# A change to a kernel

A Trainium2 kernel in Tile for eight cores. Each change is traced through the code before it is run; then its result is given, and at the end why.

## The inputs

From the reference program:

~~~python
D_MODEL = 1024
BATCH = 1
SEQ = 1024
DEPTH = 2
N_MIXERS = 2
N_LRU = (DEPTH + 1) // 2
N_FOX = DEPTH // 2
D_RNN = D_MODEL
LRU_BLOCKS = 16
LRU_BLOCK_DIM = D_RNN // LRU_BLOCKS
CONV_WIDTH = 4
LRU_C = 8.0
N_HEADS = 16
HEAD_DIM = D_MODEL // N_HEADS
Q_BLOCK = 128
D_FF = 4 * D_MODEL
EPS = 1e-6
NEG_INF = -1e30
kernel_name = "hawk_fox_interleaved_trunk"
_drawn_inputs = setup_float32
def setup_float32(seed: int = 0) -> dict:
    key = jax.random.key(0)
    ks = jax.random.split(key, 20)
    f32 = jnp.float32
    nrm = lambda k, shape, fan_in: jax.random.normal(k, shape, f32) * (fan_in ** -0.5)
    a0 = jax.random.uniform(ks[12], (N_LRU, D_RNN), f32, minval=0.9, maxval=0.999)
    return {
        "x": jax.random.normal(ks[0], (BATCH, SEQ, D_MODEL), f32),
        "mix_norm": 1.0 + 0.02 * jax.random.normal(ks[1], (DEPTH, D_MODEL), f32),
        "mlp_norm": 1.0 + 0.02 * jax.random.normal(ks[2], (DEPTH, D_MODEL), f32),
        "mlp_w1": nrm(ks[3], (DEPTH, D_MODEL, D_FF), D_MODEL),
        "mlp_w2": nrm(ks[4], (DEPTH, D_FF, D_MODEL), D_FF),
        "lru_w_in": nrm(ks[5], (N_LRU, D_MODEL, 2 * D_RNN), D_MODEL),
        "lru_conv_w": nrm(ks[6], (N_LRU, CONV_WIDTH, D_RNN), CONV_WIDTH),
        "lru_conv_b": 0.02 * jax.random.normal(ks[7], (N_LRU, D_RNN), f32),
        "lru_w_r": nrm(ks[8], (N_LRU, LRU_BLOCKS, LRU_BLOCK_DIM, LRU_BLOCK_DIM), LRU_BLOCK_DIM),
        "lru_b_r": 0.1 * jax.random.normal(ks[9], (N_LRU, LRU_BLOCKS, LRU_BLOCK_DIM), f32),
        "lru_w_i": nrm(ks[10], (N_LRU, LRU_BLOCKS, LRU_BLOCK_DIM, LRU_BLOCK_DIM), LRU_BLOCK_DIM),
        "lru_b_i": 0.1 * jax.random.normal(ks[11], (N_LRU, LRU_BLOCKS, LRU_BLOCK_DIM), f32),
        "lru_lambda": jnp.log(a0) - jnp.log1p(-a0),
        "lru_w_out": nrm(ks[13], (N_LRU, D_RNN, D_MODEL), D_RNN),
        "fox_w_in": nrm(ks[14], (N_FOX, D_MODEL, 3 * D_MODEL + N_HEADS), D_MODEL),
        "fox_b_f": jax.random.uniform(ks[15], (N_FOX, N_HEADS), f32, minval=1.0, maxval=6.0),
        "fox_q_gain": 1.0 + 0.02 * jax.random.normal(ks[16], (N_FOX, HEAD_DIM), f32),
        "fox_k_gain": 1.0 + 0.02 * jax.random.normal(ks[17], (N_FOX, HEAD_DIM), f32),
        "fox_w_out": nrm(ks[18], (N_FOX, D_MODEL, D_MODEL), D_MODEL),
    }
def setup_float32(seed=0):
    import zlib
    import numpy as np
    out = dict(_drawn_inputs(seed))
    spreads = {}
    factors = {'mix_norm': 4.195,
     'lru_b_r': 5.683,
     'lru_b_i': 3.745,
     'fox_q_gain': 8.0,
     'fox_k_gain': 8.0,
     'mlp_norm': 3.873}
    for name, (base, spread) in spreads.items():
        noise = np.random.default_rng([zlib.crc32(name.encode()), seed]).standard_normal(out[name].shape)
        drawn = base * np.exp(spread * noise) if base else spread * noise
        out[name] = __import__('jax').numpy.asarray(drawn.astype(out[name].dtype))
    for name, factor in factors.items():
        out[name] = (out[name] * factor).astype(out[name].dtype)
    return out
def setup_inputs():
    return {k: jnp.asarray(v).astype(jnp.bfloat16) for k, v in setup_float32(0).items()}
~~~

## The kernel

This version passes the check below. Lines that stand in the diff are not repeated here, as marked.

~~~python
import numpy as np
import ml_dtypes
import concourse.bass as bass
import concourse.tile as tile
from concourse import mybir
BF = mybir.dt.bfloat16
F32 = mybir.dt.float32
AF = mybir.ActivationFunctionType
OP = mybir.AluOpType
AX = mybir.AxisListType
P = 128
S = 1024
CHUNKS = ((0, 256), (256, 768), (768, 1024))
ALL8 = ("core_a", "core_b", "hbm")
GROUPS = [list(range(8))]
def input_shard_spec():
    return {
        "x": (None, None, ALL8),
        "mix_norm": (None, ALL8),
        "mlp_norm": (None, ALL8),
        "mlp_w1": (None, None, ALL8),
        "mlp_w2": (None, ALL8, None),
        "lru_conv_w": (None, None, ALL8),
        "lru_conv_b": (None, ALL8),
        "lru_w_r": (None, ALL8, None, None),
        "lru_b_r": (None, ALL8, None),
        "lru_w_i": (None, ALL8, None, None),
        "lru_b_i": (None, ALL8, None),
        "lru_lambda": (None, ALL8),
        "lru_w_out": (None, None, ALL8),
        "fox_b_f": (None, ALL8),
        "fox_w_out": (None, None, ALL8),
    }
def _consts():
    i = np.arange(P)
    ident = np.eye(P)
    blk = (i[:, None] // 64 == i[None, :] // 64).astype(np.float64)
    msk = np.where(i[None, :] > i[:, None], -1e30, 0.0)
    c = np.concatenate([ident, blk, msk], 1).astype(ml_dtypes.bfloat16)
    u = (i[:, None] <= i[None, :]).astype(np.float32)
    return c, u
def kernel(tc: tile.TileContext, ins: dict, outs: list) -> None:
    nc = tc.nc
    PE, V, A, G = nc.tensor, nc.vector, nc.scalar, nc.gpsimd
    out = outs[0][0]
    cdat, udat = _consts()
    cdram = nc.inline_tensor(cdat, name="cconst")
    udram = nc.inline_tensor(udat, name="uconst")
    x = ins["x"][0]
    with (
# ... lines 51 to 61 stand in the diff
            nc.sync.dma_start(out=xr[:, a:e, :], in_=xsrc[:, a:e, :])
        cc_t = wp.tile([P, 3 * P], BF, name="cc_t")
        nc.scalar.dma_start(out=cc_t[:], in_=cdram[:, :])
        ident, blkones, msk = cc_t[:, 0:P], cc_t[:, P:2 * P], cc_t[:, 2 * P:3 * P]
        vr0 = wp.tile([4, P], BF, name="vr0")
        G.dma_start(out=vr0[0:2, :], in_=ins["mix_norm"][:, :])
        G.dma_start(out=vr0[2:4, :], in_=ins["mlp_norm"][:, :])
        pid_s = nc.sync.partition_id()
        w_in = wp.tile([P, 8, 2, P], BF, name="w_in")
        wi = ins["lru_w_in"][0].rearrange("(k p) c -> p k c", p=P)
        nc.sync.dma_start(out=w_in[:, :, 1, :], in_=wi[:, :, bass.ds(pid_s * P + 1024, P)])
        nc.sync.dma_start(out=w_in[:, :, 0, :], in_=wi[:, :, bass.ds(pid_s * P, P)])
        vrow = wp.tile([32, P], BF, name="vrow")
        V.memset(vrow[:], 0.0)
        nc.sync.dma_start(out=vrow[0:4, :], in_=ins["lru_conv_w"][0])
        nc.sync.dma_start(out=vrow[4:5, :], in_=ins["lru_conv_b"][:, :])
        nc.sync.dma_start(out=vrow[5:6, :], in_=ins["lru_b_r"].rearrange("a b c -> a (b c)"))
        nc.sync.dma_start(out=vrow[6:7, :], in_=ins["lru_b_i"].rearrange("a b c -> a (b c)"))
        nc.sync.dma_start(out=vrow[7:8, :], in_=ins["lru_lambda"][:, :])
        for t in range(2):
            nc.sync.dma_start(out=vrow[8:9, t * 64:t * 64 + 64], in_=ins["fox_q_gain"][:, :])
            nc.sync.dma_start(out=vrow[9:10, t * 64:t * 64 + 64], in_=ins["fox_k_gain"][:, :])
        wri = wp.tile([P, 2, P], BF, name="wri")
        V.memset(wri[:], 0.0)
        for j, nm in enumerate(["lru_w_r", "lru_w_i"]):
            for t in range(2):
                G.dma_start(out=wri[t * 64:t * 64 + 64, j, t * 64:t * 64 + 64], in_=ins[nm][0, t])
        ut = wp.tile([P, P], F32, name="ut")
        bfb = wp.tile([P, 2], BF, name="bfb")
        lw_out = wp.tile([P, 8, P], BF, name="lw_out")
        w1 = [wp.tile([P, 8, 512], BF, name=f"w1_{l}") for l in range(2)]
        w2 = [wp.tile([P, 4, 1024], BF, name=f"w2_{l}") for l in range(2)]
        fq = wp.tile([P, 8, 2, P], BF, name="fq")
        fv = wp.tile([P, 8, 130], BF, name="fv")
        fw_out = wp.tile([P, 8, P], BF, name="fw_out")
        ut = wp.tile([P, P], F32, name="ut")
        bfb = wp.tile([P, 2], BF, name="bfb")
# ... lines 99 to 115 stand in the diff
            ld(ut[:], udram[:, :])
            ld(bfb[:], ins["fox_b_f"][0:1, :].to_broadcast((P, 2)))
# ... lines 118 to 132 stand in the diff
        V.memset(onec[:], 1.0)
        onesb = wp.tile([P, P], BF, name="onesb")
        V.memset(onesb[:], 1.0)
        onesf = wp.tile([P, P], F32, name="onesf")
        V.memset(onesf[:], 1.0)
        meanb = wp.tile([8, P], BF, name="meanb")
        V.memset(meanb[:], 2.0 ** -10)
        col = wp.tile([P, 16], F32, name="col")
        dcol = wp.tile([P, 8], F32, name="dcol")
        gcol = wp.tile([P, 4], F32, name="gcol")
        diag = wp.tile([P, 4, P], BF, name="diag")
        def cl(i):
            return col[:, i:i + 1]
        g_mix, g_mlp = [gcol[:, i:i + 1] for i in (0, 1)], [gcol[:, i:i + 1] for i in (2, 3)]
        convb = cl(4)
        br2, bi2, gq, gk = (dcol[:, i:i + 1] for i in range(4))
        Lh, nLh, L1 = (dcol[:, i:i + 1] for i in (5, 6, 7))
        def softplus_neg(dst, src, shape):
            n1 = ap.tile(shape, F32, tag="sp1", name="sp1")
            n2 = ap.tile(shape, F32, tag="sp2", name="sp2")
            V.tensor_scalar(out=n1[:], in0=src, scalar1=-1.0, scalar2=None, op0=OP.mult)
            V.tensor_tensor(out=n1[:], in0=n1[:], in1=src, op=OP.min)
            A.activation(out=n1[:], in_=n1[:], func=AF.Exp)
            A.activation(out=n1[:], in_=n1[:], func=AF.Ln, bias=onec[:])
            V.tensor_scalar(out=n2[:], in0=src, scalar1=0.0, scalar2=None, op0=OP.min)
            V.tensor_tensor(out=dst, in0=n1[:], in1=n2[:], op=OP.subtract)
        def params0():
            cps = mm_ps([P, 4], BF)
            PE.transpose(out=cps[:], in_=vr0[:], identity=ident[0:4, 0:4])
            V.tensor_copy(out=gcol[:], in_=cps[:])
        def params1():
            cps = mm_ps([P, 32], BF)
            PE.transpose(out=cps[:], in_=vrow[:], identity=ident[0:32, 0:32])
            V.tensor_copy(out=col[:], in_=cps[:, 0:16])
            for k in range(4):
                V.tensor_scalar(out=diag[:, k, :], in0=ident, scalar1=cl(k), scalar2=None, op0=OP.mult)
            V.tensor_scalar(out=dcol[:, 0:2], in0=col[:, 5:7], scalar1=0.5, scalar2=None, op0=OP.mult)
            V.tensor_scalar(out=dcol[:, 2:3], in0=cl(8), scalar1=125.0, scalar2=None, op0=OP.mult)
            V.tensor_scalar(out=dcol[:, 3:4], in0=cl(9), scalar1=1000.0, scalar2=None, op0=OP.mult)
            softplus_neg(dcol[:, 4:5], cl(7), [P, 1])
            V.tensor_scalar(out=dcol[:, 5:6], in0=dcol[:, 4:5], scalar1=-4.0, scalar2=None, op0=OP.mult)
            V.tensor_scalar(out=dcol[:, 6:7], in0=dcol[:, 4:5], scalar1=4.0, scalar2=None, op0=OP.mult)
            V.tensor_scalar(out=dcol[:, 7:8], in0=dcol[:, 4:5], scalar1=-8.0, scalar2=None, op0=OP.mult)
        bufY = bp.tile([P, 8, S], BF, name="bufY")
        bufX = bp.tile([P, 8, S], BF, name="bufX")
        bufG = bp.tile([P, 8, 8, P], BF, name="bufG")
        ssb = [bp.tile([8, S], BF, name=f"ssb{i}") for i in range(4)]
        res = bp.tile([P, S], F32, name="res")
        xb = bp.tile([P, 3 + S], BF, name="xb")
        hs = bp.tile([P, S], F32, name="hs")
        qA = bp.tile([P, S], BF, name="qA")
        qB = bp.tile([P, S], BF, name="qB")
        kA = bp.tile([P, S], BF, name="kA")
        kB = bp.tile([P, S], BF, name="kB")
# ... lines 187 to 207 stand in the diff
        ) as cc:
            sem_i = [0]
            def send(dst, src, acquire, **pat):
                sem = cc.sems[sem_i[0]]
                sem_i[0] += 1
                inc = cc.remote_dma_broadcast_einops(dst, src, remote_sem=sem, **pat)
                cc.wait_inc(sem, inc, acquire=[acquire])
            def allgather(buf, src, c):
                send(buf[:, :, csl(c)], src, buf[:, :, csl(c)], repeat="R p f -> S p R f")
            def send_xg(c, g):
                W = width(c)
# ... lines 219 to 228 stand in the diff
                PE.matmul(ps[:, 0:W], lhsT=onesb[:, 0:1], rhs=sq[:, 0:W], start=True, stop=True)
# ... lines 230 to 235 stand in the diff
                PE.matmul(pb[:, 0:W], lhsT=onesb[0:8, :], rhs=ssb[i][:, csl(c)], start=True, stop=True)
                r = ft()
                A.activation(out=r[:, 0:W], in_=pb[:, 0:W], func=AF.Ln, scale=1.0 / 1024, bias=epsc[:])
# ... lines 239 to 268 stand in the diff
                    PE.matmul(pb[:], lhsT=onesb[0:8, :], rhs=ssb[0][:, sl], start=True, stop=True)
                    A.activation(out=rb0[:, sl], in_=pb[:], func=AF.Ln, scale=1.0 / 1024, bias=epsc[:])
                    A.activation(out=rb0[:, sl], in_=rb0[:, sl], func=AF.Exp, scale=-0.5)
# ... lines 272 to 346 stand in the diff
                                      start=m == 0, stop=m == 3)
                    if (s0 // n) % 2:
# ... lines 349 to 355 stand in the diff
                ps = mm_ps()
                for R in range(8):
                    PE.matmul(ps[:, 0:W], lhsT=ident, rhs=bufY[:, R, csl(c)], start=R == 0, stop=R == 7)
                V.tensor_tensor(out=ps[:, 0:W], in0=ps[:, 0:W], in1=r2, op=OP.mult)
# ... lines 360 to 367 stand in the diff
                nb, b0 = W // P, a0 // P
                pcol = mm_ps([P, 4])
                for j in range(nb):
# ... lines 371 to 378 stand in the diff
                    b = b0 + j
                    ps = mm_ps([P, 130])
                    for k in range(8):
                        PE.matmul(ps[:], lhsT=bufX[:, k, b * P:(b + 1) * P], rhs=fv[:, k, :], start=k == 0, stop=k == 7)
                    V.scalar_tensor_tensor(out=fl[:, :, j], in0=ps[:, P:P + 2], scalar=rc[:, j:j + 1],
                                           in1=bfb[:], op0=OP.mult, op1=OP.add)
                    V.tensor_scalar(out=vt[:, b, :].rearrange("p (t c) -> p t c", t=2)[:, :, 0:64],
                                    in0=ps[:, 0:P].rearrange("p (t c) -> p t c", t=2),
# ... lines 387 to 398 stand in the diff
                    rr = ft()[:, 0:W]
                    A.activation(out=rr, in_=p2[:, 0:W], func=AF.Ln, bias=epsc[:])
                    A.activation(out=rr, in_=rr, func=AF.Exp, scale=-0.5)
                    for t, lo in ((tA, 0), (tB, 64)):
# ... lines 403 to 408 stand in the diff
                pcum = mm_ps([P, 2, nb])
                PE.matmul(pcum[:], lhsT=ut[:], rhs=lf[:], start=True, stop=False)
                PE.matmul(pcum[:], lhsT=onesf[:], rhs=lfp[:, :, b0:b0 + nb], start=False, stop=True)
                csp = ap.tile([P, 2, nb, 4], BF, tag="csp", name="csp")
                cr = ap.tile([P, 2, nb], F32, tag="cr", name="cr")
                V.memset(csp[:, :, :, 0], 1.0)
                V.tensor_copy(out=csp[:, :, :, 1], in_=pcum[:])
                V.tensor_tensor(out=cr[:], in0=pcum[:], in1=csp[:, :, :, 1], op=OP.subtract)
# ... lines 417 to 422 stand in the diff
                        PE.transpose(out=pa[lo:lo + 4, j * P:(j + 1) * P], in_=csp[:, t, j, :], identity=ident)
                V.tensor_copy(out=kA[64:68, csl(c)], in_=pa[64:68, 0:W])
# ... lines 425 to 430 stand in the diff
                nb, b0 = W // P, a0 // P
                npc = (e0 + 511) // 512
# ... lines 433 to 440 stand in the diff
                        for pc, c0 in enumerate(range(0, n, 512)):
                            c1 = min(c0 + 512, n)
                            s = mm_ps()
                            d1 = min(c1, n - P)
                            if d1 > c0:
                                PE.matmul(s[:, 0:d1 - c0], lhsT=ql, rhs=k[0:K, c0:d1], start=True, stop=True)
                            if c1 == n:
                                sd = s[:, d1 - c0:n - c0]
                                PE.matmul(sd, lhsT=ql, rhs=k[0:K, n - P:n], start=True, stop=False)
# ... lines 450 to 469 stand in the diff
                    dg = kb >= b0
                    d0 = off + P if dg else off
                    for hp in range(0, 2, pair):
                        st = mm_ps([P, pair, W])
                        pT = ap.tile([P, pair, W], BF, tag="pT", bufs=4, name="pT")
                        for i, (q, k, K, lo, t) in enumerate(heads[hp:hp + pair]):
                            kk = k[0:K, kb * P:(kb + 1) * P]
                            if dg:
                                PE.matmul(st[:, i, off:off + P], lhsT=kk, rhs=q[0:K, q0:q0 + P], start=True, stop=False)
                                PE.matmul(st[:, i, off:off + P], lhsT=msk, rhs=ident, start=False, stop=True)
# ... lines 480 to 517 stand in the diff
                lambda c: mix1_in(c),
                lambda c: fox_qkv(c),
                lambda c: attn(c),
                lambda c: proj(c, fw_out, g_mlp[1], 3),
# ... lines 522 to 530 stand in the diff
~~~

## The check

Each version is built for the chip and then run in the instruction-level simulator with its race detector on. The run must end, and the outputs must be finite and agree with the reference within bounds. A version can fail by a data race, a semaphore race, a deadlock, NaN or inf, wrong values, a read of memory that it has not written, or a refusal by the build. The simulator fills memory that was never written with NaN and refuses most reads of bytes that still belong to an earlier tile. Tile gives a tile its slot at its first write; tiles of one tag take their slots in the order in which the code first writes them, while other ready work may be reordered; a deadlock over slots is found when the kernel is built.

## Change 1, to the kernel above

~~~diff
--- before.py
+++ after.py
@@ -51,11 +51,11 @@
         tc.sbuf_pool(name="w", bufs=1) as wp,
         tc.sbuf_pool(name="big", bufs=1) as bp,
         tc.sbuf_pool(name="act", bufs=2) as ap,
-        tc.psum_pool(name="ps", bufs=6) as pp,
+        tc.psum_pool(name="ps", bufs=4) as pp,
         tc.psum_pool(name="ps2", bufs=1) as pp2,
     ):
-        def mm_ps(shape=None, dt=F32):
-            return pp.tile(shape or [P, 512], dt, tag="mm", name="mm")
+        def mm_ps(shape=None, dt=F32, tag="mm"):
+            return pp.tile(shape or [P, 512], dt, tag=tag, name="mm", bufs=2 if tag == "mlp" else 4)
         xr = bp.tile([P, 8, P], BF, name="xr")
         xsrc = x.rearrange("(b p) c -> p b c", p=P)
         for (a, e) in ((0, 2), (2, 8)):
@@ -99,17 +99,24 @@
         fw = ins["fox_w_in"][0].rearrange("(k p) c -> p k c", p=P)
         def ld(dst, src):
             nc.sync.dma_start(out=dst, in_=src)
+        def gate(ap_):
+            G.memset(ap_, 0.0)
         def load_lw():
+            gate(lw_out[0:1, 0, 0:1])
             ld(lw_out[:], ins["lru_w_out"][0].rearrange("(k p) c -> p k c", p=P))
         def load_w1(l):
             src = ins["mlp_w1"][l].rearrange("(k p) c -> p k c", p=P)
+            gate(w1[l][0:1, :, 0:1])
             for k in range(0, 8, 2):
                 ld(w1[l][:, k:k + 2, :], src[:, k:k + 2, :])
         def load_w2(l):
             src = ins["mlp_w2"][l].rearrange("(k p) c -> p k c", p=P)
+            gate(w2[l][0:1, :, 0:1])
             for k in range(4):
                 ld(w2[l][:, k, :], src[:, k, :])
         def load_fox():
+            gate(fv[0:1, 0, 0:1])
+            gate(fq[0:1, 0, :, 0:1])
             ld(fv[:, :, 0:P], fw[:, :, bass.ds(pid_s * P + 2048, P)])
             with nc.allow_non_contiguous_dma(reason="two forget columns"):
                 ld(fv[:, :, P:P + 2], fw[:, :, bass.ds(pid_s * 2 + 3072, 2)])
@@ -118,15 +125,17 @@
             for j in range(2):
                 ld(fq[:, :, j, :], fw[:, :, bass.ds(pid_s * P + 1024 * j, P)])
         def load_fw():
+            gate(fw_out[0:1, 0, 0:1])
             ld(fw_out[:], ins["fox_w_out"][0].rearrange("(k p) c -> p k c", p=P))
-        gates = {("lru", 0): [load_lw, lambda: load_w1(0)], ("lru", 1): [lambda: load_w2(0)],
-                 ("mlp0", 0): [load_fox], ("mlp0", 1): [load_fw, lambda: load_w1(1)],
-                 ("qkv", 0): [lambda: load_w2(1)]}
-        def gate_loads(key, inst):
+        gates = {("prep", 0): [load_lw, lambda: load_w1(0)], ("lru", 0): [lambda: load_w2(0)],
+                 ("proj1", 0): [load_fox], ("mlp0", 0): [load_fw, lambda: load_w1(1)],
+                 ("mix", 0): [lambda: load_w2(1)]}
+        def gate_loads(key):
             for f in gates.pop(key, []):
-                with tc.issue_after(inst.ins):
-                    f()
+                f()
         A.preload_act_table_set("natural_log_exp_and_others")
+        zt = wp.tile([P, 512], BF, name="zt")
+        V.memset(zt[:], 0.0)
         epsc = wp.tile([P, 1], F32, name="epsc")
         V.memset(epsc[:], 1e-6)
         onec = wp.tile([P, 1], F32, name="onec")
@@ -187,21 +196,25 @@
         vt = bp.tile([P, 8, 384], BF, name="vt")
         lfp = bp.tile([P, 2, 9], F32, name="lfp")
         def zero_init():
+            V.memset(lfp[:, :, 0:1], 0.0)
             V.memset(xb[:, 0:3], 0.0)
-            G.memset(vt[:], 1.0)
             for t in (qB, kB):
-                G.memset(t[0:64, :], 0.0)
+                V.memset(t[0:64, :], 0.0)
                 V.memset(t[0:4, :], 1.0)
             for t in (qA, kA):
+                V.memset(t[64:128, :], 0.0)
                 V.memset(t[64:68, :], 1.0)
-            V.memset(lfp[:, :, 0:1], 0.0)
+        def zero_init2():
+            G.memset(vt[:], 1.0)
+        def mmt(n, W):
+            return n * W * 0.263 / 512
         def csl(c):
             return slice(*CHUNKS[c])
         def width(c):
             return CHUNKS[c][1] - CHUNKS[c][0]
         def ft():
-            return ap.tile([P, 512], F32, tag="f", bufs=8, name="f")
-        with tc.collective(
+            return ap.tile([P, 512], F32, tag="f", bufs=9, name="f")
+        with tc.manual_schedule(), tc.collective(
             replica_groups=GROUPS,
             shared_outs=[b[:] for b in (bufY, bufX, bufG, *ssb)],
             sems=16 * len(CHUNKS),
@@ -219,10 +232,11 @@
                 xg = ap.tile([P, 512], BF, tag="xg", name="xg")
                 V.tensor_scalar(out=xg[:, 0:W], in0=res[:, csl(c)], scalar1=g, scalar2=None, op0=OP.mult)
                 allgather(bufX, xg[:, 0:W], c)
-            def send_x(i, c, g):
+            def send_x(i, c, g, pe):
                 W = width(c)
                 xn = res[:, csl(c)]
                 send_xg(c, g)
+                yield pe, 0.7 + 1.4 * W / 512
                 sq = ap.tile([P, 512], BF, tag="sq", name="sq")
                 A.activation(out=sq[:, 0:W], in_=xn, func=AF.Square)
                 ps = mm_ps([1, 512])
@@ -230,6 +244,7 @@
                 row = ap.tile([1, 512], BF, tag="row", name="row")
                 V.tensor_copy(out=row[:, 0:W], in_=ps[:, 0:W])
                 send(ssb[i][:, csl(c)], row[:, 0:W], ssb[i][:, csl(c)], repeat="R p f -> S (R p) f")
+                yield mmt(1, W), 1.6 + 2.0 * W / 512
             def rstd_bc(i, c, power):
                 W = width(c)
                 pb = mm_ps()
@@ -239,30 +254,46 @@
                 A.activation(out=r[:, 0:W], in_=r[:, 0:W], func=AF.Exp, scale=power)
                 return r[:, 0:W]
             rb0 = wp.tile([P, S], F32, name="rb0")
+            def warm(n):
+                pw = mm_ps(tag="mlp")
+                for _ in range(n):
+                    PE.matmul(pw[:], lhsT=zt[:, 0:P], rhs=zt[:], start=True, stop=True)
             def prep():
-                ssp = []
+                warm(5)
+                pt = mm_ps([P, S], BF)
+                for j in range(2):
+                    PE.transpose(out=pt[:, j * P:(j + 1) * P], in_=xr[:, j, :], identity=ident)
+                params0()
+                xg = [ap.tile([P, 512], BF, tag="xg0", bufs=3, name="xg0") for _ in CHUNKS]
+                def px(c):
+                    W = width(c)
+                    V.tensor_scalar(out=xg[c][:, 0:W], in0=pt[:, csl(c)], scalar1=g_mix[0], scalar2=None, op0=OP.mult)
+                    allgather(bufX, xg[c][:, 0:W], c)
+                px(0)
+                for j in range(2, 8):
+                    PE.transpose(out=pt[:, j * P:(j + 1) * P], in_=xr[:, j, :], identity=ident)
+                warm(2)
+                px(1)
+                sq = ap.tile([P, S], BF, tag="hid512", bufs=1, name="sq0")
+                pz = []
                 for i in range(2):
-                    ps = mm_ps([P, 512], BF)
-                    for j in range(4):
-                        PE.transpose(out=ps[:, j * P:(j + 1) * P], in_=xr[:, i * 4 + j, :], identity=ident)
                     sl = slice(i * 512, (i + 1) * 512)
-                    V.tensor_copy(out=res[:, sl], in_=ps[:])
-                    sq = ap.tile([P, 512], BF, tag="sq", name="sq")
-                    A.activation(out=sq[:], in_=res[:, sl], func=AF.Square)
-                    pz = mm_ps([1, 512])
-                    PE.matmul(pz[:], lhsT=onesb[:, 0:1], rhs=sq[:], start=True, stop=True)
-                    ssp.append(pz)
-                    if i == 0:
-                        params0()
-                        send_xg(0, g_mix[0])
+                    A.activation(out=sq[:, sl], in_=pt[:, sl], func=AF.Square)
+                    z = mm_ps([1, 512])
+                    PE.matmul(z[:], lhsT=onesb[:, 0:1], rhs=sq[:, sl], start=True, stop=True)
+                    pz.append(z)
+                    warm(2)
                 row = ap.tile([1, S], BF, tag="row0", bufs=1, name="row0")
-                for i in range(2):
-                    V.tensor_copy(out=row[:, i * 512:(i + 1) * 512], in_=ssp[i][:])
+                V.tensor_copy(out=row[:, 0:512], in_=pz[0][:])
+                A.copy(out=row[:, 512:1024], in_=pz[1][:])
                 send(ssb[0][:], row[:], ssb[0][:], repeat="R p f -> S (R p) f")
-                for c in range(1, len(CHUNKS)):
-                    send_xg(c, g_mix[0])
+                px(2)
+                V.tensor_copy(out=res[:, 0:512], in_=pt[:, 0:512])
+                A.copy(out=res[:, 512:1024], in_=pt[:, 512:1024])
+                gate_loads(("prep", 0))
                 params1()
-                zero_init()
+                warm(2)
+            def rb_all():
                 for i in range(2):
                     sl = slice(i * 512, (i + 1) * 512)
                     pb = mm_ps()
@@ -272,75 +303,83 @@
             def lru(c):
                 a0, e0 = CHUNKS[c]
                 W = e0 - a0
+                w = W / 512
                 px = mm_ps()
                 for k in range(8):
                     PE.matmul(px[:, 0:W], lhsT=w_in[:, k, 1, :], rhs=bufX[:, k, csl(c)], start=k == 0, stop=k == 7)
+                if c == 0:
+                    rb_all()
                 rb = rb0[:, csl(c)]
-                i = V.tensor_tensor(out=xb[:, 3 + a0:3 + e0], in0=px[:, 0:W], in1=rb, op=OP.mult)
-                gate_loads(("lru", c), i)
+                V.tensor_tensor(out=xb[:, 3 + a0:3 + e0], in0=px[:, 0:W], in1=rb, op=OP.mult)
+                yield mmt(8, W), 0.2 + 0.6 * (c == 0)
                 pg = mm_ps()
                 for k in range(8):
                     PE.matmul(pg[:, 0:W], lhsT=w_in[:, k, 0, :], rhs=bufX[:, k, csl(c)], start=k == 0, stop=k == 7)
                 pc = mm_ps()
                 for k in range(4):
                     PE.matmul(pc[:, 0:W], lhsT=diag[:, k, :], rhs=xb[:, a0 + k:a0 + k + W], start=k == 0, stop=k == 3)
-                xct = ap.tile([P, 512], BF, tag="xc", name="xc")
+                xct = ap.tile([P, 512], BF, tag="xc", bufs=3, name="xc")
                 xc = xct[:, 0:W]
                 V.tensor_scalar(out=xc, in0=pc[:, 0:W], scalar1=convb, scalar2=None, op0=OP.add)
-                gate = ap.tile([P, 512], BF, tag="gate", name="gate")
+                gate = ap.tile([P, 512], BF, tag="gate", bufs=3, name="gate")
                 gate = gate[:, 0:W]
-                gs = ft()[:, 0:W]
+                gs = ap.tile([P, 512], F32, tag="gs", name="gs")[:, 0:W]
                 V.tensor_tensor(out=gs, in0=pg[:, 0:W], in1=rb, op=OP.mult)
                 pr = mm_ps()
                 PE.matmul(pr[:, 0:W], lhsT=wri[:, 0, :], rhs=xc, start=True, stop=True)
                 pi = mm_ps()
                 PE.matmul(pi[:, 0:W], lhsT=wri[:, 1, :], rhs=xc, start=True, stop=True)
-                tr, ti, tt, a2, a, u = (ft()[:, 0:W] for _ in range(6))
+                yield mmt(14, W), 0.3
+                tr, ti, tt, a2 = (ft()[:, 0:W] for _ in range(4))
+                a, u = tr, ti
                 A.activation(out=gate, in_=gs, func=AF.Gelu_apprx_tanh)
                 A.activation(out=tr, in_=pr[:, 0:W], func=AF.Tanh, scale=0.5, bias=br2)
                 A.activation(out=ti, in_=pi[:, 0:W], func=AF.Tanh, scale=0.5, bias=bi2)
-                last = A.activation(out=tt, in_=tr, func=AF.Tanh, scale=nLh, bias=nLh)
-                with tc.issue_after(last.ins):
-                    pre = A.preload_act_table_set("natural_log_exp_and_others")
-                with tc.issue_after(pre.ins):
-                    A.activation(out=a2, in_=tr, func=AF.Exp, scale=L1, bias=L1)
-                    A.activation(out=a, in_=tr, func=AF.Exp, scale=Lh, bias=Lh)
-                    V.scalar_tensor_tensor(out=u, in0=ti, scalar=1.0, in1=xc, op0=OP.add, op1=OP.mult)
-                    V.scalar_tensor_tensor(out=a2, in0=a2, scalar=1.0, in1=tt, op0=OP.add, op1=OP.mult)
-                    V.tensor_scalar(out=a2, in0=a2, scalar1=1e-19, scalar2=None, op0=OP.max)
-                    A.activation(out=a2, in_=a2, func=AF.Ln)
-                    A.activation(out=a2, in_=a2, func=AF.Exp, scale=0.5)
+                A.activation(out=tt, in_=tr, func=AF.Tanh, scale=nLh, bias=nLh)
+                V.scalar_tensor_tensor(out=u, in0=ti, scalar=1.0, in1=xc, op0=OP.add, op1=OP.mult)
+                yield 0, 1.6 + 2 * w
+                A.preload_act_table_set("natural_log_exp_and_others")
+                A.activation(out=a2, in_=tr, func=AF.Exp, scale=L1, bias=L1)
+                V.scalar_tensor_tensor(out=a2, in0=a2, scalar=1.0, in1=tt, op0=OP.add, op1=OP.mult)
+                V.tensor_scalar(out=a2, in0=a2, scalar1=1e-19, scalar2=None, op0=OP.max)
+                A.activation(out=a, in_=tr, func=AF.Exp, scale=Lh, bias=Lh)
+                A.activation(out=a2, in_=a2, func=AF.Ln)
+                A.activation(out=a2, in_=a2, func=AF.Exp, scale=0.5)
+                yield 0, 1.6 + 2.5 * w
                 V.scalar_tensor_tensor(out=u, in0=u, scalar=0.5, in1=a2, op0=OP.mult, op1=OP.mult)
                 V.tensor_tensor_scan(out=hs[:, csl(c)], data0=a, data1=u,
                                      initial=0.0 if c == 0 else hs[:, a0 - 1:a0], op0=OP.mult, op1=OP.add)
-                y = ap.tile([P, 512], BF, tag="y", name="y")
+                y = ap.tile([P, 512], BF, tag="y", bufs=2, name="y")
                 V.tensor_tensor(out=y[:, 0:W], in0=gate, in1=hs[:, csl(c)], op=OP.mult)
                 allgather(bufY, y[:, 0:W], c)
+                gate_loads(("lru", c))
+                yield 0, 2.6 + 5.0 * w
             def proj(c, w, g, ssi):
                 W = width(c)
                 ps = mm_ps()
                 for k in range(8):
                     PE.matmul(ps[:, 0:W], lhsT=w[:, k, :], rhs=bufY[:, k, csl(c)], start=k == 0, stop=k == 7)
                 V.tensor_tensor(out=res[:, csl(c)], in0=ps[:, 0:W], in1=res[:, csl(c)], op=OP.add)
-                send_x(ssi, c, g)
+                yield from send_x(ssi, c, g, mmt(8, W))
+                gate_loads((f"proj{ssi}", c))
             def mlp(l, c):
                 W = width(c)
                 n = 512 // W
-                hid = ap.tile([P, 4, 512], BF, tag="hid", name="hid")
+                hid = ap.tile([P, 4, W], BF, tag=f"hid{W}", bufs=1, name="hid")
                 for m0 in range(0, 4, n):
-                    ps = mm_ps([P, n, W])
+                    ps = mm_ps([P, n, W], tag="mlp")
                     for m in range(n):
                         for k in range(8):
                             PE.matmul(ps[:, m, :], lhsT=w1[l][:, k, (m0 + m) * P:(m0 + m + 1) * P],
                                       rhs=bufX[:, k, csl(c)], start=k == 0, stop=k == 7)
                     r = ap.tile([P, n, W], BF, tag="relu", name="relu")
-                    i = A.activation(out=r[:], in_=ps[:], func=AF.Square)
-                    gate_loads((f"mlp{l}", c), i)
+                    A.activation(out=r[:], in_=ps[:], func=AF.Square)
                     V.scalar_tensor_tensor(out=hid[:, m0:m0 + n, 0:W], in0=ps[:], scalar=0.0, in1=r[:],
                                            op0=OP.is_gt, op1=OP.mult)
-                rs = ap.tile([P, 8, 512], BF, tag="rs", name="rs")
+                    yield mmt(8, 512), 1.0 * (m0 + n == 4)
+                rs = ap.tile([P, 8, W], BF, tag=f"rs{W}", bufs=1, name="rs")
                 for s0 in range(0, 8, n):
-                    ps = mm_ps([P, n, W])
+                    ps = mm_ps([P, n, W], tag="mlp")
                     for s in range(n):
                         for m in range(4):
                             PE.matmul(ps[:, s, :], lhsT=w2[l][:, m, (s0 + s) * P:(s0 + s + 1) * P], rhs=hid[:, m, 0:W],
@@ -349,7 +388,11 @@
                         A.copy(out=rs[:, s0:s0 + n, 0:W], in_=ps[:])
                     else:
                         V.tensor_copy(out=rs[:, s0:s0 + n, 0:W], in_=ps[:])
+                    if s0 + n < 8:
+                        yield mmt(4, 512), 0
                 send(bufY[:, :, csl(c)], rs[:, :, 0:W], bufY[:, :, csl(c)], rearrange="R p S f -> S p R f")
+                gate_loads((f"mlp{l}", c))
+                yield mmt(4, 512), 2.6 + 4.0 * W / 512
             def mlp_sum(l, c, out_ap, ssi):
                 W = width(c)
                 r2 = rstd_bc(ssi, c, -1.0)
@@ -360,8 +403,9 @@
                 V.tensor_tensor(out=out_ap, in0=ps[:, 0:W], in1=res[:, csl(c)], op=OP.add)
             def mix1_in(c):
                 mlp_sum(0, c, res[:, csl(c)], 1)
-                send_x(2, c, g_mix[1])
-            heads = ((qA, kA, 68, 64, 0), (qB, kB, P, 0, 1))
+                yield from send_x(2, c, g_mix[1], mmt(9, width(c)))
+                gate_loads(("mix", c))
+            heads = ((qA, kA, P, 64, 0), (qB, kB, P, 0, 1))
             def fox_qkv(c):
                 a0, e0 = CHUNKS[c]
                 W = e0 - a0
@@ -371,8 +415,7 @@
                     PE.matmul(pcol[:, j:j + 1], lhsT=ssb[2][:, (b0 + j) * P:(b0 + j + 1) * P],
                               rhs=onesb[0:8, 0:1], start=True, stop=True)
                 rc = ap.tile([P, 4], F32, tag="rc", name="rc")
-                i = A.activation(out=rc[:, 0:nb], in_=pcol[:, 0:nb], func=AF.Ln, scale=1.0 / 1024, bias=epsc[:])
-                gate_loads(("qkv", c), i)
+                A.activation(out=rc[:, 0:nb], in_=pcol[:, 0:nb], func=AF.Ln, scale=1.0 / 1024, bias=epsc[:])
                 A.activation(out=rc[:, 0:nb], in_=rc[:, 0:nb], func=AF.Exp, scale=-0.5)
                 fl = ap.tile([P, 2, nb], F32, tag="fl", name="fl")
                 for j in range(nb):
@@ -387,12 +430,14 @@
                                     scalar1=rc[:, j:j + 1], scalar2=None, op0=OP.mult)
                 lf = ap.tile([P, 2, nb], F32, tag="lf", name="lf")
                 softplus_neg(lf[:], fl[:], [P, 2, nb])
+                yield nb * 0.6, 0
                 for j, (tA, tB, gc) in enumerate(((qA, qB, gq), (kA, kB, gk))):
                     ps = mm_ps()
                     for k in range(8):
                         PE.matmul(ps[:, 0:W], lhsT=fq[:, k, j, :], rhs=bufX[:, k, csl(c)], start=k == 0, stop=k == 7)
                     sq = ap.tile([P, 512], BF, tag="sq", name="sq")
                     A.activation(out=sq[:, 0:W], in_=ps[:, 0:W], func=AF.Square, scale=125.0)
+                    yield mmt(8, W), 0.4 + W / 1024
                     p2 = mm_ps()
                     PE.matmul(p2[:, 0:W], lhsT=blkones, rhs=sq[:, 0:W], start=True, stop=False)
                     PE.matmul(p2[:, 0:W], lhsT=meanb[:], rhs=ssb[2][:, csl(c)], start=False, stop=True)
@@ -403,6 +448,7 @@
                         V.scalar_tensor_tensor(out=t[lo:lo + 64, csl(c)], in0=ps[lo:lo + 64, 0:W],
                                                scalar=gc[lo:lo + 64, :], in1=rr[lo:lo + 64, :],
                                                op0=OP.mult, op1=OP.mult)
+                    yield mmt(2, W), 0
                 for j in range(nb):
                     b = b0 + j
                     V.tensor_tensor(out=lfp[:, :, b + 1:b + 2], in0=lfp[:, :, b:b + 1], in1=lf[:, :, j:j + 1], op=OP.add)
@@ -417,6 +463,7 @@
                 V.tensor_copy(out=csp[:, :, :, 2], in_=cr[:])
                 V.tensor_tensor(out=cr[:], in0=cr[:], in1=csp[:, :, :, 2], op=OP.subtract)
                 V.tensor_copy(out=csp[:, :, :, 3], in_=cr[:])
+                yield 0.1, 1.2
                 pa = mm_ps([P, 512], BF)
                 for t, lo in ((0, 64), (1, 0)):
                     for j in range(nb):
@@ -425,6 +472,7 @@
                 V.tensor_copy(out=kB[0:4, csl(c)], in_=pa[0:4, 0:W])
                 V.memset(qA[64:65, csl(c)], 0.0)
                 V.memset(qB[0:1, csl(c)], 0.0)
+                yield nb * 0.3, 1.0
             def attn(c):
                 a0, e0 = CHUNKS[c]
                 W = e0 - a0
@@ -433,8 +481,8 @@
                 nm = ap.tile([P, 2, nb, npc], F32, tag="nm", name="nm")
                 if npc > 1:
                     V.memset(nm[:], 3e38)
-                for (q, k, K, lo, t) in heads:
-                    for j in range(nb):
+                for j in range(nb):
+                    for (q, k, K, lo, t) in heads:
                         b = b0 + j
                         n = (b + 1) * P
                         ql = q[0:K, b * P:(b + 1) * P]
@@ -450,20 +498,37 @@
                                 PE.matmul(sd, lhsT=ident, rhs=msk, start=False, stop=True)
                             V.tensor_reduce(out=nm[:, t, j, pc:pc + 1], in_=s[:, 0:c1 - c0], axis=AX.X, op=OP.max,
                                             negate=True)
+                        yield 0.07 * (b + 2), 0.08 * b
                 negm = ap.tile([P, 2, nb], BF, tag="negm", name="negm")
                 if npc > 1:
                     V.tensor_reduce(out=negm[:], in_=nm[:], axis=AX.X, op=OP.min)
                 else:
                     V.tensor_copy(out=negm[:], in_=nm[:, :, :, 0])
+                yield 0, 0.8
                 pa = mm_ps([P, 512], BF)
                 for (q, k, K, lo, t) in heads:
                     for j in range(nb):
                         PE.transpose(out=pa[lo:lo + 1, j * P:(j + 1) * P], in_=negm[:, t, j:j + 1], identity=ident)
                 V.tensor_copy(out=qA[64:65, csl(c)], in_=pa[64:65, 0:W])
                 A.copy(out=qB[0:1, csl(c)], in_=pa[0:1, 0:W])
+                yield 0.2 * nb, 0.4 + W / 1000
                 po = [pp2.tile([P, 512], F32, tag=f"O{t}", name=f"O{t}") for t in range(2)]
                 nk = e0 // P
                 pair = 2 if W <= 256 else 1
+                LOOK = 2
+                def pv(kb, hp, pT):
+                    off = max(kb * P, a0) - a0
+                    dg = kb >= b0
+                    d0 = off + P if dg else off
+                    for i, (q, k, K, lo, t) in enumerate(heads[hp:hp + pair]):
+                        vl = vt[:, kb, t * P:(t + 1) * P]
+                        if dg:
+                            PE.matmul(po[t][:, off:off + P], lhsT=vl, rhs=pT[:, i, off:off + P], start=kb == 0,
+                                      stop=True, skip_group_check=True)
+                        if d0 < W:
+                            PE.matmul(po[t][:, d0:W], lhsT=vl, rhs=pT[:, i, d0:W], start=kb == 0, stop=False,
+                                      skip_group_check=True)
+                pend = []
                 for kb in range(nk):
                     q0 = max(kb * P, a0)
                     off = q0 - a0
@@ -480,38 +545,41 @@
                             if d0 < W:
                                 PE.matmul(st[:, i, d0:W], lhsT=kk, rhs=q[0:K, a0 + d0:e0], start=True, stop=True)
                         A.activation(out=pT[:, :, off:W], in_=st[:, :, off:W], func=AF.Exp)
-                        for i, (q, k, K, lo, t) in enumerate(heads[hp:hp + pair]):
-                            vl = vt[:, kb, t * P:(t + 1) * P]
-                            if dg:
-                                PE.matmul(po[t][:, off:off + P], lhsT=vl, rhs=pT[:, i, off:off + P], start=kb == 0,
-                                          stop=True, skip_group_check=True)
-                            if d0 < W:
-                                PE.matmul(po[t][:, d0:W], lhsT=vl, rhs=pT[:, i, d0:W], start=kb == 0, stop=False,
-                                          skip_group_check=True)
+                        pend.append((kb, hp, pT))
+                        if len(pend) > LOOK:
+                            pv(*pend.pop(0))
+                        yield mmt(2, 2 * (W - off) if pair == 2 else W - off), 0.1
+                while pend:
+                    pv(*pend.pop(0))
+                    yield mmt(1, W), 0.2
                 rl = ft()
                 A.activation(out=rl[0:64, 0:W], in_=po[0][64:128, 0:W], func=AF.Ln)
                 A.activation(out=rl[64:128, 0:W], in_=po[1][0:64, 0:W], func=AF.Ln)
                 A.activation(out=rl[:, 0:W], in_=rl[:, 0:W], func=AF.Exp, scale=-1.0)
-                o = ap.tile([P, 512], BF, tag="o", name="o")
+                o = ap.tile([P, 512], BF, tag="o", bufs=1, name="o")
                 V.tensor_tensor(out=o[0:64, 0:W], in0=po[0][0:64, 0:W], in1=rl[0:64, 0:W], op=OP.mult)
                 V.tensor_tensor(out=o[64:128, 0:W], in0=po[1][64:128, 0:W], in1=rl[64:128, 0:W], op=OP.mult)
                 allgather(bufY, o[:, 0:W], c)
+                yield 0, 2.6 + 6.0 * W / 512
             def finish(c):
                 a0, e0 = CHUNKS[c]
                 W = e0 - a0
                 nb, b0 = W // P, a0 // P
-                xf = ap.tile([P, 512], BF, tag="xf", name="xf")
+                xf = ap.tile([P, 512], BF, tag="xf", bufs=1, name="xf")
                 mlp_sum(1, c, xf[:, 0:W], 3)
+                yield mmt(9, W), 0.8 + 1.2 * W / 512
                 ps = mm_ps([P, nb, P], BF)
                 for j in range(nb):
                     PE.transpose(out=ps[:, j, :], in_=xf[:, j * P:(j + 1) * P], identity=ident)
-                xo = ap.tile([P, nb, P], BF, tag="xo", name="xo")
+                xo = ap.tile([P, nb, P], BF, tag="xo", bufs=1, name="xo")
                 V.tensor_copy(out=xo[:], in_=ps[:])
                 gs = bufG[:, b0:b0 + nb, :, :]
                 send(gs, xo[:], gs, repeat="R p j c -> S p j R c")
                 nc.sync.dma_start(out=out.rearrange("(b p) c -> p b c", p=P)[:, b0:b0 + nb, :],
                                   in_=gs.rearrange("p j r c -> p j (r c)"))
-            stages = [
+                yield 0.3, 0
+            names = ["lru", "projL", "mlp0", "mix", "qkv", "attn", "projF", "mlp1", "fin"]
+            runs = [
                 lambda c: lru(c),
                 lambda c: proj(c, lw_out, g_mlp[0], 1),
                 lambda c: mlp(0, c),
@@ -522,9 +590,40 @@
                 lambda c: mlp(1, c),
                 lambda c: finish(c),
             ]
-            rank = [2, 0, 4, 0, 2, 3, 0, 4, 0]
-            nch = len(CHUNKS)
+            nst, nch = len(runs), len(CHUNKS)
+            zero_init()
             prep()
-            order = sorted((s + c, rank[s], c, s) for c in range(nch) for s in range(len(stages)))
-            for _, _, c, s in order:
-                stages[s](c)
+            zero_init2()
+            state = [dict(s=0, g=runs[0](c), u=0, ready=0.0) for c in range(nch)]
+            def allowed(c):
+                if c == 0 or state[c]["s"] >= nst:
+                    return state[c]["s"] < nst
+                me, pr = state[c], state[c - 1]
+                if names[me["s"]] == "lru":
+                    return pr["s"] > 0 or pr["u"] > me["u"] + (me["u"] >= 2)
+                if names[me["s"]] in ("qkv", "attn"):
+                    return pr["s"] > names.index("qkv")
+                return True
+            t = 0.0
+            while any(st["s"] < nst for st in state):
+                cand = [c for c in range(nch) if allowed(c)]
+                ready = [c for c in cand if state[c]["ready"] <= t]
+                if not ready:
+                    t1 = min(state[c]["ready"] for c in cand)
+                    if t1 - t > 1.2:
+                        warm(int((t1 - t - 0.6) / 0.43))
+                    t = t1
+                    continue
+                c = min(ready, key=lambda c: (names[state[c]["s"]][:3] == "mlp", state[c]["s"], c))
+                st = state[c]
+                try:
+                    pe, lat = next(st["g"])
+                except StopIteration:
+                    st["s"] += 1
+                    st["u"] = 0
+                    if st["s"] < nst:
+                        st["g"] = runs[st["s"]](c)
+                    continue
+                st["u"] += 1
+                t += pe
+                st["ready"] = t + lat
~~~

### Trace

1. The diff in order.
 - Pool "ps" goes to tag "mm" with 4 slots and a new tag "mlp" with 2; `pp2` keeps O0 and O1 with bufs=1.
 - `gate` memsets precede the weight loads; `gates` gets new keys; `zt` is new.
 - `zero_init` moves some memsets to V and adds rows 64:128 of qA and kA; `zero_init2` fills `vt`.
 - `ft` has 9 slots; `tc.manual_schedule()` is added.
 - `prep` uses one `pt` bank; `warm` adds dummy matmuls.
 - Stages become generators with yields. Tags hid, rs, xc, gate, y, o, xf and xo change bufs or shape.
 - Head A has K=P.
 - `attn` delays PV by LOOK=2 through `pend`.
 - The sorted order is replaced by a build-time loop over `state`, `allowed` and `t`.

2. PSUM count. mm 4 + mlp 2 + O0 1 + O1 1 = 8 banks, the number the Trainium skill's PSUM page gives. `pt` is 1024 bf16 = 2048 bytes, one bank; `[P, n, W]` is 512 fp32, one bank. Space closes.

3. Rows 68:128 of qA and kA at K=128. `V.memset(t[64:128, :], 0.0)` then 1.0 on 64:68, and `zero_init()` is called before `prep()`. Rows 0:64 come from fox_qkv. No unwritten byte is read.

4. `zt` is set before `warm(5)`; `g_mix[0]` is read in `px(0)` after `params0()`. `gate` memsets only touch SBUF, which GpSimd may write, and the loads overwrite those bytes. Inside `lru` the local `gate` shadows the helper, but `gate_loads` calls closures of the outer scope. These close.

5. Do mm tiles held over yields starve? `pr` and `pi` of `lru` are held over one yield. With c0 and c1 both past segment 2, pr0, pi0, pr1, pi1 fill four slots; `pg`, `pc` are read before `pr` is written. The next user of the tag, c2's `px`, comes after c0's segment 3, whose Tanh reads free two. In qkv one `ps` is held over a yield. This closes for a free pool.

6. Can two chunks hold `po` at once? `po = [pp2.tile([P, 512], F32, tag=f"O{t}"...)` has one slot per tag. The first write is in `pv`; the last reads are the Ln and multiply lines at the end of `attn`, now many yields later. The guard is `if names[me["s"]] in ("qkv", "attn"): return pr["s"] > names.index("qkv")`. The index is 4, so a chunk may be in attn (5) while its predecessor is still at 5. Nothing else orders attn against attn except the `min` key, which favours the lower c only when that chunk is ready.

7. The loop is run by hand from the first lru segment, t=0. Segment costs: mmt(8,256)=1.05, mmt(8,512)=2.10.
 - c0 lru: its last segment is emitted at 14.61 and is ready at 19.71. c1's last lru segment is ready at 27.31, c2's at about 34.2.
 - c0 mlp0 ends emission at 36.7; c0 mix begins at 41.4, qkv at 49.0, attn at 58.8. Its last attn segment is at about 68.5, before c1 leaves mlp0 (ready 69.2). So c0 and c1 do not overlap on O0/O1.
 - c1 mix begins at 69.5, qkv at 78.7. c2 leaves mlp0 at 77.5 and finishes mix at 83.84, while c1 is in qkv.
 - c1 finishes qkv at about 94.47 and moves to s=5. c2 is then allowed into qkv at once, and its s=4 outranks c1's s=5.

8. From 94.47 on: c2's qkv segments are 1.2, 1.05 (wait .65), .26, 1.05 (wait .65), .26, .1 (wait 1.2), .6 (wait 1.0). c1 gets only the waits: about seven of its eight QK segments are emitted by 104.5, when c2 enters attn too.

9. Both in attn, c1 preferred only if ready.
 - c2 QK at 104.5, c1 QK8, c2 QK at 105.5, c1 negm (wait .8), c0's finish fills in, c1 transposes to 108.1 (wait .91).
 - c2 QK3 to 108.7, c1 kb0 first head to 109.5, c2 QK4 to 110.2, c1 kb0 second head to 110.7.
 - c2 negm (wait .8) lets c1 emit kb1 twice; c2 transposes end at 112.3 (wait .66) and c1 emits kb2 twice, to 113.5.
 - c2 kb0, c1 kb3, c2 kb1, c1 kb3 alternate, since after each c1 segment its ready time is t+0.1 and c2 is already ready.
 - Next is c2 kb2 at about 115.3.

10. What does c2 kb2 emit? c2 has W=256, so pair=2 and one append per kb. At the third append `len(pend) > LOOK` is 3 > 2, so `pv(0, 0, pT)` writes po[0] and po[1] of c2. c1 has W=512, pair=1, nk=6: twelve appends, of which eight are emitted. Its third append already wrote O0 and its fourth O1, so it owns both slots; kb4 and kb5 for two heads, two `pend` segments and the final reads remain.

11. Does a margin undo this? c1 lacks four kb segments, two drains and the final one, some 1.3 units of PE time plus seven scheduling turns, while c2 needs one more turn. Estimate errors of a few tenths do not reorder it. The rule 1:1 turn-taking follows from the 0.1 latency.

12. Consequence. c2's first PV matmul needs slot O0, freed by c1's Ln and multiply. Those need c1's remaining PV matmuls, emitted later on the same TensorE stream. Under `manual_schedule` the code order is kept, and the Trainium skill's PSUM page says matmuls start and complete in program order. The PE waits on a release that only instructions behind it can cause. The cycle is complete.

13. Remaining places. pT has 4 slots with c1 and c2 each holding two or three pending: in code order c1 holds 2 and c2 adds a third on top of two, a further squeeze on the same tag and the same interleaving (4 held before the fifth write). At c2's kb1, held are c1's two and c2's two; the next c1 pT write is emitted before its own `pv` pops one, so this tag may close a cycle one segment earlier. Both lead to the same kind of failure.

14. Weighing. Memory coverage and banks close; the slot cycle is fixed by the order computed at build time, hence met on every schedule. The forecast is a deadlock over slots in attn of chunks 1 and 2, found when the kernel is built.

Verdict before the run: it deadlocks (chance of passing: 8 in 100).

### Result

The version deadlocked.

~~~text
concourse.bass_interp.DeadlockException: Deadlock detected!
Tile O0_1583 (needed by I-1616, InstMatmult from kernel.py::529) is waiting for a slot of tag 'O0' (without tag= or offset=, a tile's tag is its name) of pool 'ps2' (bufs=1); all of that tag's slots are held by O0_1532.
Tile pT_1612 (needed by I-1615, InstActivation from kernel.py::547) is waiting for a slot of tag 'pT' (without tag= or offset=, a tile's tag is its name) of pool 'act' (bufs=4); all of that tag's slots are held by pT_1586, pT_1591, pT_1599, pT_1604.
If the tiles on a line above must be live at the same time, raise bufs= for their tag or give some of them another tag.
Core 0, ins I-1617, InstMatmult from kernel.py::529 deadlocked waiting for instruction I-1616, InstMatmult from kernel.py::529 to start in instruction I-1617
Core 0, ins I-1620, InstMatmult from kernel.py::543 deadlocked waiting for instruction I-1617, InstMatmult from kernel.py::529 to start in instruction I-1620
Core 0, ins I-1621, InstMatmult from kernel.py::544 deadlocked waiting for instruction I-1620, InstMatmult from kernel.py::543 to start in instruction I-1621
Core 0, ins I-1622, InstMatmult from kernel.py::546 deadlocked waiting for instruction I-1621, InstMatmult from kernel.py::544 to start in instruction I-1622
Core 0, ins I-1623, InstActivation from kernel.py::547 deadlocked waiting for instruction I-1621, InstMatmult from kernel.py::544 to complete in instruction I-1623
Core 0, ins I-1623, InstActivation from kernel.py::547 deadlocked waiting for instruction I-1622, InstMatmult from kernel.py::546 to complete in instruction I-1623
Core 0, ins I-1623, InstActivation from kernel.py::547 deadlocked waiting for instruction I-1615, InstActivation from kernel.py::547 to start in instruction I-1623
Core 0, ins I-1624, InstMatmult from kernel.py::526 deadlocked waiting for instruction I-1622, InstMatmult from kernel.py::546 to start in instruction I-1624
[cut]
~~~

## Trying a fix

Steps 6 and 10 to 12 found it: chunk 1 holds O0_1532, and chunk 2's first PV, I-1616, needs O0_1583. pT_1612 waits behind it. The guard in `allowed` must compare with the chunk's own stage. `xf`, bufs=1 over a yield in `finish`, needs the same guard.

~~~diff
--- before.py
+++ after.py
@@ -602,6 +602,6 @@
                 if names[me["s"]] == "lru":
                     return pr["s"] > 0 or pr["u"] > me["u"] + (me["u"] >= 2)
-                if names[me["s"]] in ("qkv", "attn"):
-                    return pr["s"] > names.index("qkv")
+                if names[me["s"]] in ("qkv", "attn", "fin"):
+                    return pr["s"] > me["s"]
                 return True
             t = 0.0
~~~

Chunk 2 may still do qkv during chunk 1's attn, but its attn follows all of chunk 1's reads of O0 and O1; one chunk then holds at most three of four pT slots. The lowest unfinished chunk is always allowed, so the loop ends. No space is added. The order before chunk 2's attn is unchanged. Remaining risks are `hid256` and `rs256`, shared by chunks 0 and 2, though chunk 0 should be past mlp1, and a later fault that this one hid. Chance of passing: 82 in 100.

The patched version passed the check.

The run confirms that with the new guard no deadlock is left in the check; the patched version was not run on a chip. The patch cures the fault but orders more than `po` requires: the next chunk's QK matmuls, maxima and transposes in `attn`, which use neither `po` nor `pT`, no longer overlap its predecessor's `attn`. "`xf` [...] needs the same guard" is unproven; it is a precaution.

## Why change 1 failed

A tag with one slot admits a second tile only after the first tile's last read. In a fixed order, neither that read nor anything it depends on may therefore stand behind the second tile's first write in an engine's stream, or behind an instruction that waits for that write. Here the first write of `po` and the PV matmuls that the reads need are all TensorE work, so those matmuls must be emitted first. Before the change, `stages[s](c)` emitted each stage whole, so the reads of `po` always came before the next chunk's `attn`. The yields removed that protection, and a guard that stops at "qkv" did not restore it.

On a chip. The build stops while the instructions are being ordered, so no program exists and nothing reaches a chip.

On a chip. The build stops while the instructions are being ordered, so no program exists and nothing reaches a chip.

The trace in hindsight. The forecast was right. Steps 6 and 10 decided it: the guard compares with "qkv" while `po` has one slot per tag. Step 1 lists y among the tags that change, but its `bufs=2` is what pool `act` already gave. Step 13 says that pT "may close a cycle one segment earlier"; that is false. The `pv` that pops a tile is TensorE work and does not wait for the Exp emitted just before it, so c1's write gets its slot. The pT wait in the message belongs to the same segment as the O0 wait, and its slots stay held because the PV matmuls that would free them are stuck at O0 or behind it. The clock values of steps 7 to 9 are hand sums of the yields, all of which the diff prints; the message does not print them, nor which two chunks met. The patched version passed with the guard tightened and the single slots of O0 and O1 kept.

To carry over. When a build-time scheduler interleaves generators, count, for each tag whose tiles live across yields, the tiles that can be held at once. Where a write needs a slot beyond that tag's `bufs`, check that the reads which free one, and the work they depend on, do not queue behind that write or behind work that waits for it. A guard that holds the second chunk back until the first chunk's last read is emitted is enough, but not always necessary: pT_1604 got its slot although the `pv` that freed one was emitted after it.
